# A change to a kernel

A Trainium2 kernel in raw Bass. Each change is traced through the code before it is run; then its result is given, and at the end why.

## The inputs

From the reference program:

~~~python
D_MODEL = 2048
BATCH = 1
SEQ = 128
DEPTH = 1
DEC_BATCH = 1
DEC_SEQ = 256
PAST_LEN = 128
GRID_W = 64
N_HEADS = 16
N_KV_HEADS = 4
HEAD_DIM = D_MODEL // N_HEADS
Q_WIDTH = N_HEADS * HEAD_DIM
KV_WIDTH = N_KV_HEADS * HEAD_DIM
HY_WIDTH = D_MODEL // 2
HY_SHORT_K = 3
HY_EMB_DIM = 33
HY_FILTER_HIDDEN = 64
HY_FAST_DECAY = 0.3
HY_SLOW_DECAY = 1.5
HY_DECAY_TARGET = 1e-2
N_BRANCH = 2
IN_WIDTH = Q_WIDTH + 2 * KV_WIDTH + 3 * HY_WIDTH + N_BRANCH * D_MODEL
N_EXPERTS = 16
EXPERT_FF = D_MODEL // 2
CAPACITY_FACTOR = 2
Q_BLOCK = 128
ROPE_THETA = 10000.0
NORM_EPS = 1e-6
kernel_name = 'hybrid_diffusion_attn_hyena_ec_step'
~~~

The reference program's inputs, by name, type and shape:

~~~text
x_prompt: float32 [1, 128, 2048]
x_sample: float32 [1, 256, 2048]
cache_k_ctx: float32 [1, 1, 128, 4, 128]
cache_v_ctx: float32 [1, 1, 128, 4, 128]
c: float32 [1, 2048]
c_ctx: float32 [2048]
w_ada: float32 [1, 2048, 12288]
b_ada: float32 [1, 12288]
g_pre_mix: float32 [1, 2048]
g_post_mix: float32 [1, 2048]
g_pre_ffn: float32 [1, 2048]
g_post_ffn: float32 [1, 2048]
w_in: float32 [1, 2048, 10240]
q_norm_g: float32 [1, 128]
k_norm_g: float32 [1, 128]
w_attn_o: float32 [1, 2048, 2048]
hy_conv_w: float32 [1, 3, 3072]
hy_conv_b: float32 [1, 3072]
hy_f1_w: float32 [1, 33, 64]
hy_f1_b: float32 [1, 64]
hy_sin_freq: float32 [1, 64]
hy_f2_w: float32 [1, 64, 64]
hy_f2_b: float32 [1, 64]
hy_f3_w: float32 [1, 64, 2048]
hy_skip: float32 [1, 1024]
w_hy_o: float32 [1, 1024, 2048]
w_out: float32 [1, 2048, 2048]
w_router: float32 [1, 2048, 16]
w_exp_gate: float32 [1, 16, 2048, 1024]
w_exp_up: float32 [1, 16, 2048, 1024]
w_exp_down: float32 [1, 16, 1024, 2048]
~~~

## The kernel

This version passes the check below. Parts that the changes do not touch are left out, as marked.

~~~python
from contextlib import ExitStack
import math
import numpy as np
import concourse.bass as bass
from concourse import mybir
F32 = mybir.dt.float32
ALU = mybir.AluOpType
ACT = mybir.ActivationFunctionType
AX_X = mybir.AxisListType.X
ds = bass.ds
P = 128
D = 2048
KT = D // P
NC_ = 512
HK = 8
TC, TL = 128, 256
T = TC + TL
MT = T // P
SEG = ((0, TC), (TC, T))
# ... lines 20 to 25 left out
NE = 16
FF = D // 2
CAPC, CAPL = 2 * TC // NE, 2 * TL // NE
SLOTS = CAPC + CAPL
EPS = 1e-6
# ... lines 31 to 35 left out
PI_A = 6.28125
PI_B = float(np.float32(np.round((TWO_PI - PI_A) * 2 ** 20) / 2 ** 20))
PI_C = float(np.float32(TWO_PI - PI_A - PI_B))
# ... lines 39 to 44 stand in the diff
T_ID, T_SEL2, T_SEL16, T_SLOT = 0, 128, 130, 146
N_TABS = 178
def paired(k):
    return slice(2 * P * (k // 2) + k % 2, 2 * P * (k // 2 + 1), 2)
def build(nc, x_prompt, x_sample, cache_k, cache_v, cols, w_ada, w_in, qk_g, w_attn_o, f1_w, f_vec, f2_w,
# ... lines 50 to 52 left out
    with ctx:
        def sb(name, n):
            return ctx.enter_context(nc.sbuf_tensor(name, [P, n], F32))
        def sem(name):
            return ctx.enter_context(nc.semaphore(name))
        def view(t, off, *dims):
            n = int(np.prod(dims))
            v = t[:, off:off + n]
            if len(dims) == 1:
                return v
            names = "abcd"[:len(dims)]
            return v.rearrange(f"p ({' '.join(names)}) -> p {' '.join(names)}",
                               **{k: d for k, d in zip(names[1:], dims[1:])})
        ring_t = sb("ring", 4 * HK * NC_)
        RA, RB, RC = sb("RA", MT * D), sb("RB", MT * D), sb("RC", MT * D)
        RE, RF, RG = sb("RE", 2 * MT * D), sb("RF", 3072), sb("RG", 2048)
        KC = sb("KC", N_COLS + N_TABS)
        MODS = sb("MODS", 192 + 64 + 64)
        SM = sb("SM", 136)
        ring = view(ring_t, 0, 4, HK, NC_)
# ... lines 73 to 75 left out
        ident = KC[:, N_COLS + T_ID:N_COLS + T_ID + P]
        sel2 = KC[:, N_COLS + T_SEL2:N_COLS + T_SEL2 + 2]
        sel16 = KC[:, N_COLS + T_SEL16:N_COLS + T_SEL16 + 16]
        slot_no = KC[:, N_COLS + T_SLOT:N_COLS + T_SLOT + 32]
        mod = view(MODS, 0, 96, 2)
        amp = view(MODS, 192, 2, KT, 2)
        gout = view(MODS, 256, 2, KT, 2)
        spec = view(RA, 0, 3, 2, HYW)
        kT = view(RA, 0, NKV, T + PAST)
        prob, probT = view(RA, 2048, 2 * 384 + TC), view(RA, 2944, 896)
# ... lines 86 to 92 stand in the diff
        dft_t = view(RC, 3072, 2560)
        fwd_l, fwd_c = view(RC, 3072, 2, 2, TL), view(RC, 4096, 2, TC)
        inv_l, inv_c = view(RC, 4352, 2, 2, TL), view(RC, 5376, 2, TC)
        rope_t = view(RC, 5632, 2, 2, HD)
        mixT = view(RC, 0, KT, T)
        selG = view(RC, 0, MT, NE, P)
        facc = view(RC, 0, MT, D)
# ... lines 100 to 107 left out
        uN = view(RE, 9216, MT, HYW)
        kN, vN = view(RE, 3072, MT, KVW), view(RE, 4608, MT, KVW)
        q_at = ((RF, 0), (RE, 6144), (RE, 7680), (RE, 9216))
# ... lines 111 to 116 stand in the diff
        f_g = view(RE, 2 * D + P, MT, D)
        sq_scr = view(RF, 0, D)
        t_a, t_b = view(RF, 1536, NC_), view(RF, 2048, NC_)
        gain_b = view(RF, 2560, 2, HD)
        sig = [view(RG, 1024, T), view(RE, 11776, T)]
        selL = view(RF, 2048, 2, NE, CAPL)
        x_cur = view(RF, 0, KT, SLOTS)
        s_cur = view(RF, 768, T)
        hTe = view(RF, 1152, HK, SLOTS)
        rowbuf = view(RG, 0, NC_)
# ... lines 127 to 129 left out
        rot = view(RG, 1536, 2, 2, HD)
        wr = view(RG, 0, KT, 32)
        ones = view(RG, 512, P)
# ... lines 133 to 139 stand in the diff
        neghalf = view(SM, 124, 12)
        rstd = view(SM, 24, 12)
        rstd3 = view(SM, 24, MT, 4)
        mx = view(SM, 36, 2, 3)
        nb = view(SM, 42, 2, 3)
        rs = view(SM, 48, 2, 3)
        ri = view(SM, 54, 2, 3)
        aff = view(SM, 60, MT, NE)
# ... lines 148 to 155 stand in the diff
        blocks_used = sem("blocks_used")
        hy_tile, qkv_tile, gate_tile, proj_tile, wo_tile = (
            sem(n) for n in ("hy_tile", "qkv_tile", "gate_tile", "proj_tile", "wo_tile"))
        gate_read, mixed = sem("gate_read"), sem("mixed")
        piece_in = [sem(f"piece_in{j}") for j in range(8)]
        piece_used, gu_done, down_done = sem("piece_used"), sem("gu_done"), sem("down_done")
        small_in, x_in, filt_in, taps_in, dft_in, qk_in, cache_in, xres_in, wr_in = (
            sem(n) for n in ("small_in", "x_in", "filt_in", "taps_in", "dft_in", "qk_in", "cache_in", "xres_in", "wr_in"))
        out_done = sem("out_done")
        cond_ready, rows_copied, cols_done = sem("cond_ready"), sem("rows_copied"), sem("cols_done")
        sumsq1, ms1, rstd1, xn1 = sem("sumsq1"), sem("ms1"), sem("rstd1"), sem("xn1")
        tr1, tr1_copied = sem("tr1"), sem("tr1_copied")
        f_mm, f_arg, f_sin, f_taps, f_tapmm = (sem(n) for n in ("f_mm", "f_arg", "f_sin", "f_taps", "f_tapmm"))
        f_sumdiff, f_dft, f_spec_a, f_spec_v = (sem(n) for n in ("f_sumdiff", "f_dft", "f_spec_a", "f_spec_v"))
        mod1_read, conv_free, conv_mid = sem("mod1_read"), sem("conv_free"), sem("conv_mid")
        u_ready, u_tr, u_cp, u_dft, z_ready, z_inv, yh_done = (
            sem(n) for n in ("u_ready", "u_tr", "u_cp", "u_dft", "z_ready", "z_inv", "yh_done"))
        qkv_raw, q_ms, q_rstd, qk_done, v_done, rope_done = (
            sem(n) for n in ("qkv_raw", "q_ms", "q_rstd", "qk_done", "v_done", "rope_done"))
        at_trk, at_kT, at_trq, at_qT, at_s, at_max, at_exp, at_norm, at_trp, at_pa, at_pb, at_o, at_oc = (
# ... lines 176 to 190 stand in the diff
        sumsq4, ms4, rstd4, diag2_ready, g2_bc, g2_used, y_ready = (
            sem(n) for n in ("sumsq4", "ms4", "rstd4", "diag2_ready", "g2_bc", "g2_used", "y_ready"))
        B_HY = ADA_A // 2
        N_QKV = 4 * (B_HY + 6)
        N_GH = N_QKV + 24
        N_GA = N_GH + 12
        N_WO = N_GA + 24
# ... lines 198 to 205 left out
        def _(sp):
# ... lines 207 to 222 left out
            def half_block(n, w, h, c):
                sp.wait_ge(blocks_used, n - 3)
                sp.dma_start(ring[:, n % 4], block(w, h, c)).then_inc(landed[n % 4], 16)
            def two_tiles(n, w, c, s):
                sp.wait_ge(blocks_used, n - 3)
                sp.dma_start(wide[:, n % 4], columns_of(w, c, s)).then_inc(landed[n % 4], 16)
            for i in range(6):
                for h in range(2):
                    half_block(N_QKV + 4 * i + h, w_ada, h, 14 + i)
                for h in range(2):
                    half_block(N_QKV + 4 * i + 2 + h, w_in, h, QKV_ORDER[i])
            for c in range(4):
                two_tiles(N_GH + 3 * c, w_in, 16 + c, 0)
# ... lines 236 to 246 stand in the diff
            def gate_piece(w, e, i):
                return w[ds(e * D + i * 2 * P, 2 * P), :].rearrange("(p k) n -> p (k n)", k=2)
# ... lines 249 to 252 left out
            def expert(e, first=False, final=False):
# ... lines 254 to 283 left out
        def _(pe):
            mm, trp = nc.tensor.matmul, nc.tensor.transpose
            def ada(b, j0, rows_bank, n=None):
                for h in range(2):
                    if n is None:
                        pe.wait_ge(landed[j0 + h], b * 16 + 16)
                    else:
                        block_in(n + h)
                    for k in range(HK):
                        kk, g = h * HK + k, k % 4
                        last = mm(bank(rows_bank, p0=32 * g, p1=32 * g + 32), condS[:, kk, :],
                                  ring[:, j0 + h, k, :], start=kk < 4, stop=kk >= KT - 4)
                    last.then_inc(blocks_used, 1)
# ... lines 297 to 304 left out
            def block_in(n):
                pe.wait_ge(landed[n % 4], 16 * (n // 4) + 16)
# ... lines 307 to 319 left out
            def tokens(n, b0, lhs, free, free_at, done, then):
                for h in range(2):
                    block_in(n + h)
                    for m in range(MT):
                        if h == 0:
                            pe.wait_ge(free, free_at(m))
                        for k in range(HK):
                            last = mm(bank(b0 + m), lhs[:, h * HK + k, m * P:(m + 1) * P],
                                      ring[:, (n + h) % 4, k, :], start=(h == 0 and k == 0),
                                      stop=(h == 1 and k == HK - 1))
                        if m == MT - 1:
                            last.then_inc(blocks_used, 1)
                        elif h == 1:
                            last.then_inc(done, 1)
                        then(h, m)
# ... lines 335 to 524 left out
            def gate(n, t):
                block_in(n)
                if t > 0:
                    pe.wait_ge(gate_read, t)
                for k in range(KT):
                    last = mm(bank(F0, T), wide[:, n % 4, k, t % 2 * P:(t % 2 + 1) * P], hT[:, k, :],
                              start=k == 0, stop=k == KT - 1)
                last.then_inc(blocks_used if t % 2 else gate_tile, 1)
            pe.wait_ge(qkv_raw, 18)
            for t in range(KT):
# ... lines 535 to 543 left out
                if t > 0:
                    pe.wait_ge(mixed, t)
# ... lines 546 to 548 left out
                last.then_inc(blocks_used if j == 3 else proj_tile, 1)
            attend(NH - 1)
# ... lines 551 to 560 stand in the diff
                    last = mm(bank(F1, T), wide[:, pa % 4, k, j % 2 * P:(j % 2 + 1) * P],
                              qN[k // 4][:, k % 4, :, :].rearrange("p m d -> p (m d)"),
                              start=k == 0, stop=k == NH - 1)
                last.then_inc(blocks_used if j % 2 else proj_tile, 1)
                if j == 3:
                    ada_cols(20 + t // 4, 0)
            pe.wait_ge(mixed, 2 * KT)
            def broadcast_gates(n0, b0, one, ready, done, used):
                for n in (n0, n0 + 1):
                    pe.wait_ge(ready, n + 1)
# ... lines 571 to 601 stand in the diff
                last = trp(bank(4, P, m * P, p1=NE), aff[:, m, :], ident)
            last.then_inc(aff_tr, 1)
            pe.wait_ge(v_ready, 1)
# ... lines 605 to 631 stand in the diff
                    pe.wait_ge(e_yc, turn * 2 + (i - 1))
# ... lines 633 to 641 stand in the diff
                    else:
                        scatter(e, t // MT, t % MT, t)
                    if final and t < 4:
# ... lines 645 to 652 left out
                for i in range(KT // 2):
                    landing(2 * i)
# ... lines 655 to 660 stand in the diff
                                          xeT[:, kk, 0, :] if first else x_cur[:, kk, :],
                                          pieces[:, (2 * i + u) % 8, k * FF + n * NC_:k * FF + (n + 1) * NC_],
                                          start=kk == 0, stop=kk == KT - 1)
                            if kk == KT - 1:
                                last.then_inc(gu_done, 1)
                    if i < KT // 2 - 1:
# ... lines 667 to 672 stand in the diff
                for n in range(2):
                    pe.wait_ge(e_h, e * 2 + (n + 1))
# ... lines 675 to 699 left out
                for k in range(HK):
                    landing(16 + k)
                    for i in range(2):
                        for u in range(2):
                            last = mm(bank(2 + i, p0=64 * u, p1=64 * u + SLOTS), hTe[:, k, :],
                                      pieces[:, k, (2 * i + u) * NC_:(2 * i + u + 1) * NC_],
                                      start=k == 0, stop=k == HK - 1)
                        if k == HK - 1:
                            last.then_inc(down_done, 1)
# ... lines 709 to 715 stand in the diff
                scatter(NE, 1, m, MT + m)
        @blk.scalar
        def _(act):
            A = nc.scalar.activation
            act.dma_start(col, cols).then_inc(small_in, 16)
            act.dma_start(KC[:, N_COLS:N_COLS + N_TABS], tabs).then_inc(small_in, 16)
# ... lines 722 to 741 left out
            def rows(used, src_bank, dst):
                act.wait_ge(blocks_used, used)
                A(dst, bank(src_bank), ACT.Copy).then_inc(rows_copied, 1)
# ... lines 745 to 753 left out
            with act.Fori(0, 6) as i:
                act.wait_ge(cols_done, i + 8)
                rows(i * 4 + (4 * B_HY + 2), 7, rowbuf)
                for j in range(4):
# ... lines 758 to 761 left out
                    A(hyT[:, ds(i * 4 + j, 1), :], bank(j, T), ACT.Identity,
                      bias=col[:, ds(i * 4 + (C_CB + j), 1)],
                      scale=col[:, ds(i * 4 + (C_CW + 24 + j), 1)]).then_inc(conv_mid, 1)
# ... lines 765 to 819 left out
            def exponentials(h):
                act.wait_ge(at_max, h + 1)
                for t, (lo, hi) in enumerate(((0, 384), (384, 768), (768, 896))):
                    src = (bank(B_S[0], 384), bank(B_S[1], 384), bank(B_S[0], TC, 384))[t]
                    A(prob[:, lo:hi], src, ACT.Exp, bias=nb[:, h % 2, t:t + 1], scale=SCALE,
                      accum_out=rs[:, h % 2, t:t + 1])
# ... lines 826 to 830 left out
            def half_tanh(n, t):
                if t % 2:
                    act.wait_ge(blocks_used, n + 1)
                else:
                    act.wait_ge(gate_tile, t // 2 + 1)
                if t > 1:
                    act.wait_ge(mixed, t - 1)
                A(sig[t % 2], bank(F0, T), ACT.Tanh, scale=0.5).then_inc(gate_read, 1)
            for t in range(KT):
# ... lines 840 to 844 left out
                A(probT[:, 0:512], bank(B_P[0]), ACT.Copy).then_inc(at_pa, 1)
# ... lines 846 to 848 left out
            act.wait_ge(at_oc, NH)
            act.dma_start(res[:, 0, :], x_prompt).then_inc(xres_in, 16)
# ... lines 851 to 860 stand in the diff
                    if m < MT - 1:
                        act.wait_ge(wo_tile, 2 * q + m + 1)
                    else:
# ... lines 864 to 900 stand in the diff
                    A(act_s[0:SLOTS, :], bank(n, p1=SLOTS), ACT.Silu).then_inc(e_silu, 1)
                if first:
                    scatter_matrices(range(8, 12))
                for i in range(2):
                    act.wait_ge(down_done, e * 2 + (i + 1))
                    for u in range(2):
                        last = A(ye[64 * u:64 * u + SLOTS, i, :], bank(2 + i, p0=64 * u, p1=64 * u + SLOTS),
# ... lines 908 to 917 stand in the diff
                act.drain()
        @blk.gpsimd
        def _(pool):
            g_ = nc.gpsimd
            g_.memset(condS[:, :, :], 0.0).then_inc(cond_ready, 1)
            g_.memset(neghalf, -0.5)
            pool.drain()
            def inv_root(src_sem, n, cols_, done):
                pool.wait_ge(src_sem, n)
                g_.tensor_tensor(rstd[:, 0:cols_], ss[:, 0:cols_], neghalf[:, 0:cols_],
                                 ALU.pow).then_inc(done, 1)
            inv_root(ms1, 1, MT, rstd1)
            with pool.Fori(0, 5) as i:
                pool.wait_ge(q_ms, i + 1)
                g_.tensor_tensor(rstd, ss, neghalf, ALU.pow).then_inc(q_rstd, 1)
            pool.wait_ge(mod3_read, 1)
            g_.memset(wr[:, :, :], 0.0)
            g_.memset(ones, 1.0).then_inc(wr_zero, 1)
            pool.wait_ge(wr_zero, 1)
# ... lines 937 to 944 stand in the diff
                if not first:
                    pool.wait_ge(e_sc, e * 12)
                g_.tensor_copy(s_cur, scat[:, ds(e, 1), :].rearrange("p o t -> p (o t)")).then_inc(sc_st, 1)
            def next_inputs(e, first=False):
                if not first:
                    pool.wait_ge(gu_done, e * 2)
                g_.tensor_copy(x_cur[:, :, :], xeT[:, :, ds(e + 1, 1), :].rearrange("p k o s -> p k (o s)"))\
                    .then_inc(xe_st, 1)
            next_inputs(0, first=True)
# ... lines 954 to 960 stand in the diff
            g_.memset(ones2, 1.0).then_inc(wr_zero, 1)
            scatter_matrix(NE - 1)
            for m in range(MT):
                pool.wait_ge(ms4, m + 1)
                g_.tensor_tensor(rstd[:, m:m + 1], smx[:, m:m + 1], neghalf[:, m:m + 1],
                                 ALU.pow).then_inc(rstd4, 1)
        @blk.vector
        def _(dve):
            V = nc.vector
            ts_, tt, stt = V.tensor_scalar, V.tensor_tensor, V.scalar_tensor_tensor
            def mean_square(sem_in, n_in, cols_, width, done):
                dve.wait_ge(sem_in, n_in)
                ts_(ss[:, 0:cols_], ss[:, 0:cols_], 1.0 / width, EPS, ALU.mult, ALU.add).then_inc(done, 1)
# ... lines 974 to 1005 left out
            def modulate_a(i):
                dve.wait_ge(cols_done, 2 * i + 2)
                for part in (SHIFT1, SCALE1):
                    lo = part * KT + 4 * i
# ... lines 1010 to 1181 left out
            def merge(t):
                dve.wait_ge(gate_read, t + 1)
                if t < KT:
                    if t % 4 == 3:
                        dve.wait_ge(blocks_used, N_GH + 3 * (t // 4) + 3)
                    else:
                        dve.wait_ge(proj_tile, t - t // 4 + 1)
                    stt(out=mixT[:, t, :], in0=sig[t % 2], scalar=1.0, in1=bank(F1, T),
                        op0=ALU.add, op1=ALU.mult).then_inc(mixed, 1)
# ... lines 1191 to 1197 stand in the diff
                stt(out=s, in0=s, scalar=1.0, in1=bank(F1, T), op0=ALU.add, op1=ALU.mult)
                dve.drain()
                tt(mixT[:, u, :], mixT[:, u, :], s, ALU.add).then_inc(mixed, 1)
# ... lines 1201 to 1224 left out
            def gate_rows(which, dst, b0, ready, bc, used, n0=0, n1=8):
# ... lines 1226 to 1228 left out
                for n in range(n0, n1):
# ... lines 1230 to 1233 left out
                    if n + 2 < 8:
                        diagonals(which, n + 2, ready)
# ... lines 1236 to 1273 stand in the diff
            dve.drain()
            V.reciprocal(smx, smx)
            dve.drain()
            tt(aff[:, :, :], aff[:, :, :], over_experts(smx), ALU.mult).then_inc(aff_ready, 1)
            dve.wait_ge(aff_tr, 1)
# ... lines 1279 to 1290 left out
            dve.drain()
            tt(cum[0:NE, :], cum[0:NE, :], wk[0:NE, :], ALU.mult).then_inc(v_ready, 1)
# ... lines 1293 to 1305 stand in the diff
                    last = tt(selG[:, m, :, 64 * u + o:64 * u + o + n], s,
# ... lines 1307 to 1325 stand in the diff
            def products_to_columns(e, n):
                dve.wait_ge(e_htr, e * 2 + (n + 1))
                V.tensor_copy(hTe[:, 4 * n:4 * n + 4, :],
                              bank(2 + n, 4 * SLOTS).rearrange("p (k s) -> p k s", k=4)).then_inc(e_hT, 1)
            def gates(n):
                gate_rows(1, g2_rows, 2, diag2_ready, g2_bc, g2_used, n, n + 2)
            def expert(e, final=False):
                for t in range(4):
                    accumulate(e, t // MT, t % MT, t)
                    if final:
                        if t == 0:
                            dve.wait_ge(wr_zero, 2)
                        gates(2 * t)
                products(e, 0)
                products(e, 1)
                products_to_columns(e, 0)
                products_to_columns(e, 1)
                accumulate(e, 1, 1, 4)
                accumulate(e, 1, 2, 5)
            products(0, 0)
            products(0, 1)
# ... lines 1347 to 1353 stand in the diff
            expert(NE - 1, final=True)
            def finish(m):
                dve.wait_ge(rstd4, m + 1)
                stt(out=res[:, m, :], in0=f_g[:, m, :], scalar=rstd[:, m:m + 1], in1=res[:, m, :],
                    op0=ALU.mult, op1=ALU.add).then_inc(y_ready, 1)
            def last_sum(i, m):
                accumulate(NE, i, m, MT * i + m)
                dve.drain()
                for q in (2 * i, 2 * i + 1):
                    qs = slice(q * NC_, (q + 1) * NC_)
# ... lines 1364 to 1375 left out
def tables():
# ... lines 1377 to 1386 left out
    parts = []
# ... lines 1388 to 1401 left out
        lo, hi = math.log(1e-2) / 1.5, math.log(1e-2) / 0.3
# ... lines 1403 to 1456 left out
~~~

## The check

Each version is built for the chip and then run in the instruction-level simulator with its race detector on. The run must end, and the outputs must be finite and agree with the reference within bounds. A version can fail by a data race, a semaphore race, a deadlock, NaN or inf, wrong values, a read of memory that it has not written, or a refusal by the build. The simulator fills memory that was never written with NaN and refuses most reads of bytes that still belong to an earlier tile. The race detector takes semaphore waits and drains, with what follows from them, as order. Queue order serves between TensorE's matmuls and transposes, except in the row-tile case below; on another engine it does not order a compute instruction's write after an earlier compute instruction's read, whatever the distance. It also counts as data races, when nothing orders them, two engines on one PSUM bank and 32-partition quadrant, reads included; two matmuls from different row tiles of one tiling mode into one bank and quadrant; and two Pool instructions in which different Q7 cores both read or both write the same 16 partitions, the cores being counted from each operand's start partition. A wait on an engine's compute instruction covers its earlier compute instructions. Most reads of SBUF or PSUM bytes last written under another tensor's name are refused, padding included.

## Change 1, to the kernel above

~~~diff
--- before.py
+++ after.py
@@ -39,6 +39,8 @@
 PI_IN = 3.1415925
 ADA_A = 8
 PIECES, RELEASES = 24, 21
+NE1 = 6
+NE2 = NE - NE1
 SHIFT1, SCALE1, GATE1, SHIFT2, SCALE2, GATE2 = range(6)
 C_COND, C_BADA, C_GPRE1, C_GPOST1, C_GPRE2, C_GPOST2, C_CW, C_CB, C_SKIP = 0, 32, 128, 144, 160, 176, 192, 264, 288
 N_COLS = 296
@@ -86,7 +88,6 @@
         qT = view(RA, 3840, T)
         res = view(RA, 0, MT, D)
         hT = view(RB, 0, KT, T)
-        g_rows = view(RB, 0, 2, D)
         scat = view(RB, 0, NE, T)
         xn = view(RC, 0, MT, D)
         Z = view(RC, 0, 3, 2, NC_)
@@ -111,6 +112,10 @@
         qN = [view(t, off, 4, MT, HD) for t, off in q_at]
         kcN, vcN = view(RE, 10752, KVW), view(RE, 11264, KVW)
         mix = view(RE, 0, MT, D)
+        wr_amp = view(RE, 6144, 2, KT, 32)
+        wr_shift = view(RE, 7168, 2, KT, NE)
+        wr_sum, b_row = view(RE, 7680, 2 * NE), view(RE, 7712, 2, NE)
+        g_rows = view(RE, 8192, 2, D)
         xeT = view(RE, 0, KT, NE, SLOTS)
         g2_rows = view(RE, 0, 2, D)
         ones2 = view(RE, 2 * D, P)
@@ -133,7 +138,9 @@
         diag = view(RF, 2048, 2, NC_)
         lgr = view(RG, 512, T)
         selC = view(RG, 512, NE, CAPC)
-        aT, wk, cum = view(RG, 896, T), view(RG, 1280, T), view(RG, 1664, T)
+        sel1L, sel1C = view(RG, 768, 2, NE1 * CAPL), view(RG, 768 + 2 * NE1 * CAPL, NE1 * CAPC)
+        sel2C = view(KC, 0, NE2 * CAPC)
+        wk, cum = view(RG, 1280, T), view(RG, 1664, T)
         act_s, h_s = view(RF, 1536, NC_), view(RG, 0, 2, NC_)
         ye = view(RG, 1024, 2, NC_)
         ss = view(SM, 0, 12)
@@ -148,8 +155,10 @@
         vsel = view(SM, 0, MT, NE)
         smx = view(SM, 108, MT)
         m8 = view(SM, 112, 8)
+        rstd_r, ss_r = view(SM, 48, MT), view(SM, 51, MT)
         PS = ctx.enter_context(nc.psum_tensor("PS", [P, 8, 512], F32))
         F0, F1, B_Q, B_S, B_P, B_O = 3, 4, 5, (0, 1), (2, 7), 6
+        B_T = (0, 1, 6, 7)
         def bank(b, n=512, off=0, p0=0, p1=P):
             return PS[p0:p1, b, off:off + n]
         landed = [sem(f"landed{j}") for j in range(4)]
@@ -176,15 +185,16 @@
             sem(n) for n in ("at_trk", "at_kT", "at_trq", "at_qT", "at_s", "at_max", "at_exp", "at_norm",
                              "at_trp", "at_pa", "at_pb", "at_o", "at_oc"))
         mod2_read, mod3_read = sem("mod2_read"), sem("mod3_read")
-        wo_cp, ms2, rstd2, diag_ready, g_bc, g_used = (
-            sem(n) for n in ("wo_cp", "ms2", "rstd2", "diag_ready", "g_bc", "g_used"))
-        res_ready, sumsq3, ms3, rstd3s, xn2, tr2, tr2_v, tr2_a = (
-            sem(n) for n in ("res_ready", "sumsq3", "ms3", "rstd3s", "xn2", "tr2", "tr2_v", "tr2_a"))
-        wr_zero, lg_mm, lg_cp, lg_nat, lg_sub, lg_exp, aff_ready, aff_tr, v_ready, v_tr, sel_ready = (
-            sem(n) for n in ("wr_zero", "lg_mm", "lg_cp", "lg_nat", "lg_sub", "lg_exp", "aff_ready", "aff_tr",
-                             "v_ready", "v_tr", "sel_ready"))
-        gat_l, gat_c, gat_lv, gat_ca = (sem(n) for n in ("gat_l", "gat_c", "gat_lv", "gat_ca"))
-        sg_ready, sg_tr, sg_cp = sem("sg_ready"), sem("sg_tr"), sem("sg_cp")
+        wo_mul, ms2, rstd2, diag_ready, g_bc, g_used = (
+            sem(n) for n in ("wo_mul", "ms2", "rstd2", "diag_ready", "g_bc", "g_used"))
+        wr_zero, wr_split, b_mm, b_copied = (sem(n) for n in ("wr_zero", "wr_split", "b_mm", "b_copied"))
+        res_ready, sumsq3, sumsq_r, ms3, rstd3s, tr2, tr2_v, tr2_a = (
+            sem(n) for n in ("res_ready", "sumsq3", "sumsq_r", "ms3", "rstd3s", "tr2", "tr2_v", "tr2_a"))
+        lg_mm, lg_cp, lg_nat, lg_sub, lg_exp, aff_ready, aff_tr, v_ready, v_tr, sel_ready, sel2_ready = (
+            sem(n) for n in ("lg_mm", "lg_cp", "lg_nat", "lg_sub", "lg_exp", "aff_ready", "aff_tr",
+                             "v_ready", "v_tr", "sel_ready", "sel2_ready"))
+        gat, gat_lv, gat_ca, gat2, gat2_a = (sem(n) for n in ("gat", "gat_lv", "gat_ca", "gat2", "gat2_a"))
+        selg_zero, sg_ready, sg_tr, sg_cp = (sem(n) for n in ("selg_zero", "sg_ready", "sg_tr", "sg_cp"))
         facc_zero, xe_st, sc_st, e_silu, e_h, e_htr, e_hT, e_yc, e_sc, e_acc = (
             sem(n) for n in ("facc_zero", "xe_st", "sc_st", "e_silu", "e_h", "e_htr", "e_hT", "e_yc", "e_sc",
                              "e_acc"))
@@ -236,11 +246,12 @@
                 two_tiles(N_GH + 3 * c + 1, w_in, 16 + c, 1)
                 half_block(N_GH + 3 * c + 2, w_hy_o, 0, c)
             for c in range(4):
-                for h in range(2):
-                    half_block(N_GA + 6 * c + h, w_ada, h, 20 + c)
                 for g in range(2):
-                    two_tiles(N_GA + 6 * c + 2 + 2 * g, w_in, 12 + c, g)
-                    two_tiles(N_GA + 6 * c + 3 + 2 * g, w_attn_o, c, g)
+                    two_tiles(N_GA + 6 * c + 4 * g, w_in, 12 + c, g)
+                    two_tiles(N_GA + 6 * c + 4 * g + 1, w_attn_o, c, g)
+                    if g == 0:
+                        for h in range(2):
+                            half_block(N_GA + 6 * c + 2 + h, w_ada, h, 20 + c)
             for c in range(4):
                 for h in range(2):
                     half_block(N_WO + 2 * c + h, w_out, h, c)
@@ -551,10 +562,10 @@
             pe.wait_ge(at_oc, NH)
             for t in range(KT):
                 n, j = N_GA + 6 * (t // 4), t % 4
-                if j == 0:
-                    ada(0, n % 4, 7, n)
-                gate(n + 2 + j // 2 * 2, KT + t)
-                pa = n + 3 + j // 2 * 2
+                if j == 2:
+                    ada(0, (n + 2) % 4, 7, n + 2)
+                gate(n + j // 2 * 4, KT + t)
+                pa = n + 1 + j // 2 * 4
                 block_in(pa)
                 pe.wait_ge(mixed, KT + t)
                 for k in range(NH):
@@ -571,31 +582,58 @@
                     if n >= 2:
                         pe.wait_ge(used, n - 1)
                     mm(bank(b0 + n % 2), one, diag[:, n % 2, :], start=True, stop=True).then_inc(done, 1)
+            def tile_columns(m):
+                for c in range(4):
+                    pe.wait_ge(res_ready, 4 * m + c + 1)
+                    if m > 0:
+                        pe.wait_ge(tr2_a, 4 * (m - 1) + c + 1)
+                    elif c >= 2:
+                        pe.wait_ge(b_copied, 1)
+                    for j in range(4):
+                        last = trp(bank(B_T[c], P, j * P), res[:, m, paired(4 * c + j)], ident)
+                    last.then_inc(tr2, 1)
+            def tile_logits(m):
+                pe.wait_ge(tr2_a, min(4 * m + 4, 10))
+                if m == 2:
+                    pe.wait_ge(tr2_v, 2)
+                for k in range(KT):
+                    g = k % 4
+                    last = mm(bank(2, P, m * P, p0=32 * g, p1=32 * g + 32), wr_amp[:, min(m, 1), k, :],
+                              hT[:, k, m * P:(m + 1) * P], start=k < 4, stop=k >= KT - 4)
+                last.then_inc(lg_mm, 1)
             def beside_out(q, h, m):
                 if q < 2 and m == MT - 1:
                     broadcast_gates(4 * q + 2 * h, 6, ones, diag_ready, g_bc, g_used)
+                if q == 2 and h == 0 and m == MT - 1:
+                    pe.wait_ge(wr_split, 2)
+                    pe.wait_ge(g_used, 8)
+                    mm(bank(6, 2 * NE), ones, wr_sum, start=True, stop=True).then_inc(b_mm, 1)
+                if q == 3 and h == 1 and m == 1:
+                    tile_columns(0)
             for q in range(4):
-                tokens(N_WO + 2 * q, 3 * (q % 2), mixT, mixed if q < 2 else wo_cp,
-                       lambda m: 2 * KT if q < 2 else 3 * (q - 2) + m + 1,
-                       wo_tile, lambda h, m: beside_out(q, h, m))
-            pe.wait_ge(xn2, MT)
-            for k in range(KT):
-                if k >= 4:
-                    pe.wait_ge(tr2_v if k % 2 == 0 else tr2_a, k // 2 - 1)
-                for m in range(MT):
-                    last = trp(bank(k % 4, P, m * P), xn[:, m, paired(k)], ident)
-                last.then_inc(tr2, 1)
-            pe.wait_ge(wr_in, 32)
-            pe.wait_ge(tr2_v, KT // 2)
-            pe.wait_ge(tr2_a, KT // 2)
-            for k in range(KT):
-                g = k % 4
-                last = mm(bank(4, T, p0=32 * g, p1=32 * g + 32), wr[:, k, :], hT[:, k, :],
-                          start=k < 4, stop=k >= KT - 4)
-            last.then_inc(lg_mm, 1)
+                for h in range(2):
+                    n = N_WO + 2 * q + h
+                    block_in(n)
+                    for m in range(MT):
+                        if h == 0 and q >= 2:
+                            pe.wait_ge(sumsq3, 3 * (q - 2) + m + 1)
+                            pe.wait_ge(wo_mul, 3 * (q - 2) + m + 1)
+                        for k in range(HK):
+                            last = mm(bank(3 * (q % 2) + m), mixT[:, h * HK + k, m * P:(m + 1) * P],
+                                      ring[:, n % 4, k, :], start=(h == 0 and k == 0), stop=(h == 1 and k == HK - 1))
+                        if m == MT - 1:
+                            last.then_inc(blocks_used, 1)
+                        elif h == 1:
+                            last.then_inc(wo_tile, 1)
+                        beside_out(q, h, m)
+            tile_columns(1)
+            tile_logits(0)
+            tile_columns(2)
+            tile_logits(1)
+            tile_logits(2)
             pe.wait_ge(lg_cp, 1)
             for m in range(MT):
-                last = mm(bank(5, NE, m * NE), lgr[:, m * P:(m + 1) * P], sel16, start=True, stop=True)
+                last = mm(bank(3, NE, m * NE), lgr[:, m * P:(m + 1) * P], sel16, start=True, stop=True)
             last.then_inc(lg_nat, 1)
             pe.wait_ge(aff_ready, 1)
             for m in range(MT):
@@ -605,27 +643,35 @@
             for m in range(MT):
                 last = trp(bank(5, NE, m * NE), cum[0:NE, m * P:(m + 1) * P], ident[0:NE, 0:NE])
             last.then_inc(v_tr, 1)
-            pe.wait_ge(sel_ready, 1)
-            for k in range(KT):
+            def gather(k):
                 if k >= 2:
                     pe.wait_ge(gat_lv, k - 1)
                     pe.wait_ge(gat_ca, k - 1)
-                kk = paired(k)
-                mm(bank(2 + k % 2, NE * CAPC), xn[:, 0, kk], selC[:, :, :], start=True,
-                   stop=True).then_inc(gat_c, 1)
+                b, kk, n = 4 + k % 2, paired(k), NE1 * CAPL
                 for t in range(2):
-                    last = mm(bank(k % 2), xn[:, 1 + t, kk], selL[:, t, :, :], start=t == 0, stop=t == 1)
-                last.then_inc(gat_l, 1)
-            pe.wait_ge(gat_lv, KT)
-            pe.wait_ge(gat_ca, KT)
+                    mm(bank(b, n), res[:, 1 + t, kk], sel1L[:, t, :], start=t == 0, stop=t == 1)
+                mm(bank(b, NE1 * CAPC, n), res[:, 0, kk], sel1C, start=True, stop=True).then_inc(gat, 1)
+            def gather_rest(k):
+                if k == 0:
+                    pe.wait_ge(sel2_ready, 3)
+                    pe.wait_ge(sg_cp, 12)
+                else:
+                    pe.wait_ge(gat2_a, k)
+                kk, n = paired(k), NE2 * CAPL
+                for t in range(2):
+                    mm(bank(7, n), res[:, 1 + t, kk], selL[:, t, NE1:NE, :], start=t == 0, stop=t == 1)
+                mm(bank(7, NE2 * CAPC, n), res[:, 0, kk], sel2C, start=True, stop=True).then_inc(gat2, 1)
+            pe.wait_ge(sel_ready, 3)
+            gather(0)
+            gather(1)
             def scatter_matrices(t):
                 for n in (2 * t, 2 * t + 1):
                     m, q = n // 4, n % 4
                     pe.wait_ge(sg_ready, m + 1)
-                    if n >= 4:
-                        pe.wait_ge(sg_cp, n - 3)
+                    if n >= 2:
+                        pe.wait_ge(sg_cp, n - 1)
                     for j in range(4):
-                        last = trp(bank(4 + n % 4, P, j * P), selG[:, m, 4 * q + j, :], ident)
+                        last = trp(bank(6 + n % 2, P, j * P), selG[:, m, 4 * q + j, :], ident)
                     last.then_inc(sg_tr, 1)
             def scatter(turn, i, m, t):
                 if m == 0:
@@ -633,9 +679,9 @@
                 for u in range(2):
                     n = 2 * t + u
                     pe.wait_ge(e_acc, turn * 12 + (n - 11))
-                    mm(bank(4 + n % 4), s_cur[64 * u:64 * u + SLOTS, m * P:(m + 1) * P],
+                    mm(bank(4 + n % 3), s_cur[64 * u:64 * u + SLOTS, m * P:(m + 1) * P],
                        ye[64 * u:64 * u + SLOTS, i, :], start=True, stop=True).then_inc(e_sc, 1)
-            def expert(e, first=False, final=False):
+            def expert(e, first=False, final=False, rest=False):
                 def beside(t):
                     if first:
                         scatter_matrices(t)
@@ -655,6 +701,11 @@
                     landing(2 * i + 1)
                     for k in range(2):
                         kk = 2 * i + k
+                        if first:
+                            if kk + 2 < KT:
+                                gather(kk + 2)
+                            pe.wait_ge(gat_lv, kk + 1)
+                            pe.wait_ge(gat_ca, kk + 1)
                         for n in range(2):
                             for u in range(2):
                                 last = mm(bank(n, p0=64 * u, p1=64 * u + SLOTS),
@@ -667,6 +718,8 @@
                         last.then_inc(piece_used, 2)
                     if i % 2 == 1:
                         beside(i // 2)
+                        if rest:
+                            gather_rest(4 * (e - 1) + i // 2)
                 if final:
                     pe.wait_ge(g2_used, 8)
                 beside(4)
@@ -709,7 +762,9 @@
                     if k < HK - 1:
                         last.then_inc(piece_used, 1)
             expert(0, first=True)
-            with pe.Fori(1, NE - 1) as e:
+            for e in range(1, 5):
+                expert(e, rest=True)
+            with pe.Fori(5, NE - 1) as e:
                 expert(e)
             expert(NE - 1, final=True)
             for m in range(MT):
@@ -851,10 +906,19 @@
             act.dma_start(res[:, 1:3, :], x_sample.rearrange("(m p) d -> p m d", p=P)).then_inc(xres_in, 16)
             for t in range(KT):
                 n = N_GA + 6 * (t // 4)
-                if t % 4 == 0:
+                half_tanh(n + t % 4 // 2 * 4, KT + t)
+                if t % 4 == 2:
                     act.wait_ge(cols_done, 20 + t // 4)
-                    rows(n + 2, 7, rowbuf)
-                half_tanh(n + 2 + t % 4 // 2 * 2, KT + t)
+                    rows(n + 4, 7, rowbuf)
+            def row_squares(m):
+                act.wait_ge(res_ready, 4 * m + 4)
+                A(sq_scr, res[:, m, :], ACT.Square, accum_out=ss_r[:, m:m + 1]).then_inc(sumsq_r, 1)
+                act.drain()
+            def columns_copy(m, parts):
+                for c in range(parts):
+                    act.wait_ge(tr2, 4 * m + c + 1)
+                    A(hT[:, 4 * c:4 * c + 4, m * P:(m + 1) * P], bank(B_T[c]).rearrange("p (k t) -> p k t", k=4),
+                      ACT.Copy).then_inc(tr2_a, 1)
             act.wait_ge(out_done, 32)
             for q in range(4):
                 for m in range(MT):
@@ -864,37 +928,46 @@
                         act.wait_ge(blocks_used, N_WO + 2 * q + 2)
                     A(sq_scr[:, 0:NC_], bank(3 * (q % 2) + m), ACT.Square,
                       accum_out=ss[:, 4 * m + q:4 * m + q + 1]).then_inc(sumsq3, 1)
-                    A(mix[:, m, q * NC_:(q + 1) * NC_], bank(3 * (q % 2) + m), ACT.Copy).then_inc(wo_cp, 1)
                     act.drain()
-            act.wait_ge(rstd2, 1)
-            for m in range(MT):
-                act.wait_ge(res_ready, m + 1)
-                A(sq_scr, res[:, m, :], ACT.Square, accum_out=ss[:, m:m + 1]).then_inc(sumsq3, 1)
-                act.drain()
-            for k in range(1, KT, 2):
-                act.wait_ge(tr2, k + 1)
-                for c, (lo, hi) in enumerate(SEG):
-                    last = A(hT[:, k, lo:hi], bank(k % 4, hi - lo, lo), ACT.Identity,
-                             bias=mod[:, SHIFT2 * KT + k, c:c + 1], scale=amp[:, 1, k, c:c + 1])
-                last.then_inc(tr2_a, 1)
-            act.wait_ge(lg_mm, 1)
-            A(lgr, bank(4, T), ACT.Copy).then_inc(lg_cp, 1)
+                    if q == 3 and m < 2:
+                        row_squares(m)
+                    if q == 3 and m > 0:
+                        columns_copy(m - 1, 4)
+            columns_copy(2, 2)
+            row_squares(2)
+            act.wait_ge(lg_mm, MT)
+            A(lgr, bank(2, T), ACT.Copy).then_inc(lg_cp, 1)
             act.wait_ge(lg_sub, 1)
             A(aff[:, :, :], aff[:, :, :], ACT.Exp).then_inc(lg_exp, 1)
-            for k in range(KT):
-                act.wait_ge(gat_c, k + 1)
-                A(xeT[:, k, :, CAPL:SLOTS], bank(2 + k % 2, NE * CAPC).rearrange("p (e s) -> p e s", e=NE),
+            def gathered(k):
+                act.wait_ge(gat, k + 1)
+                A(xeT[:, k, 0:NE1, CAPL:SLOTS],
+                  bank(4 + k % 2, NE1 * CAPC, NE1 * CAPL).rearrange("p (e s) -> p e s", e=NE1),
                   ACT.Identity, bias=mod[:, SHIFT2 * KT + k, 0:1], scale=amp[:, 1, k, 0:1]).then_inc(gat_ca, 1)
+            def gathered_rest(k):
+                act.wait_ge(gat2, k + 1)
+                A(xeT[:, k, NE1:NE, 0:CAPL], bank(7, NE2 * CAPL).rearrange("p (e s) -> p e s", e=NE2),
+                  ACT.Identity, bias=mod[:, SHIFT2 * KT + k, 1:2], scale=amp[:, 1, k, 1:2])
+                A(xeT[:, k, NE1:NE, CAPL:SLOTS],
+                  bank(7, NE2 * CAPC, NE2 * CAPL).rearrange("p (e s) -> p e s", e=NE2),
+                  ACT.Identity, bias=mod[:, SHIFT2 * KT + k, 0:1], scale=amp[:, 1, k, 0:1]).then_inc(gat2_a, 1)
             def scatter_matrices(parts):
                 for n in parts:
                     act.wait_ge(sg_tr, n + 1)
                     m, q = n // 4, n % 4
                     A(scat[:, 4 * q:4 * q + 4, m * P:(m + 1) * P],
-                      bank(4 + n % 4).rearrange("p (j t) -> p j t", j=4), ACT.Copy).then_inc(sg_cp, 1)
-            def expert(e, first=False):
+                      bank(6 + n % 2).rearrange("p (j t) -> p j t", j=4), ACT.Copy).then_inc(sg_cp, 1)
+            def expert(e, first=False, rest=False):
+                if first:
+                    for k in range(KT):
+                        gathered(k)
+                        if k % 4 == 1 and k > 1:
+                            scatter_matrices(range(k // 2 - 2, k // 2))
+                    scatter_matrices(range(6, 8))
+                if rest:
+                    for k in range(4):
+                        gathered_rest(4 * (e - 1) + k)
                 for n in range(2):
-                    if first:
-                        scatter_matrices(range(4 * n, 4 * n + 4))
                     act.wait_ge(gu_done, e * 2 + (n + 1))
                     if n:
                         act.wait_ge(e_h, e * 2 + 1)
@@ -908,10 +981,12 @@
                                  ACT.Copy)
                     last.then_inc(e_yc, 1)
             expert(0, first=True)
-            with act.Fori(1, NE) as e:
+            for e in range(1, 5):
+                expert(e, rest=True)
+            with act.Fori(5, NE) as e:
                 expert(e)
             for n in range(4 * MT):
-                act.wait_ge(e_acc, 4 + 12 * (NE - 1) + n + 1)
+                act.wait_ge(e_acc, 3 + 12 * (NE - 1) + n + 1)
                 m, q = n // 2 % MT, 2 * (n // (2 * MT)) + n % 2
                 A(act_s, facc[:, m, q * NC_:(q + 1) * NC_], ACT.Square,
                   accum_out=ss[:, 4 * m + q:4 * m + q + 1]).then_inc(sumsq4, 1)
@@ -937,8 +1012,12 @@
             for j in range(2):
                 pool.dma_start(wr.rearrange("p (c j) e -> p c j e", j=2)[:, :, j, 0:NE],
                                w_router.rearrange("(c p j) e -> p c j e", p=P, j=2)[:, :, j, :]).then_inc(wr_in, 16)
-            inv_root(ms2, 1, MT, rstd2)
-            inv_root(ms3, 1, MT, rstd3s)
+            for m in range(MT):
+                pool.wait_ge(ms2, m + 1)
+                g_.tensor_tensor(rstd[:, m:m + 1], smx[:, m:m + 1], neghalf[:, m:m + 1], ALU.pow).then_inc(rstd2, 1)
+            pool.wait_ge(ms3, 1)
+            g_.tensor_tensor(rstd_r, ss_r, neghalf[:, 0:MT], ALU.pow).then_inc(rstd3s, 1)
+            g_.memset(selG[:, :, :, :], 0.0).then_inc(selg_zero, 1)
             pool.wait_ge(gat_lv, KT)
             pool.wait_ge(gat_ca, KT)
             def scatter_matrix(e, first=False):
@@ -954,7 +1033,11 @@
             pool.wait_ge(sg_cp, 12)
             scatter_matrix(0, first=True)
             g_.memset(facc[:, :, :], 0.0).then_inc(facc_zero, 1)
-            with pool.Fori(1, NE - 1) as e:
+            with pool.Fori(1, 5) as e:
+                scatter_matrix(e)
+                next_inputs(e)
+            pool.wait_ge(gat2_a, KT)
+            with pool.Fori(5, NE - 1) as e:
                 scatter_matrix(e)
                 next_inputs(e)
             pool.drain()
@@ -1191,7 +1274,7 @@
                     return
                 u = t - KT
                 if u % 2:
-                    dve.wait_ge(blocks_used, N_GA + 6 * (u // 4) + 4 + u % 4 // 2 * 2)
+                    dve.wait_ge(blocks_used, N_GA + 6 * (u // 4) + 2 + u % 4 // 2 * 4)
                 else:
                     dve.wait_ge(proj_tile, 12 + u // 2 + 1)
                 s = sig[t % 2]
@@ -1236,38 +1319,60 @@
                 dve.drain()
             dve.wait_ge(wr_zero, 1)
             gate_rows(0, g_rows, 6, diag_ready, g_bc, g_used)
-            for q in range(4):
+            dve.wait_ge(wr_in, 32)
+            for c in range(2):
+                tt(wr_amp[:, c, :, :], wr[:, :, :], amp[:, 1, :, c].unsqueeze(2).to_broadcast([P, KT, 32]), ALU.mult)
+                tt(wr_shift[:, c, :, :], wr[:, :, 0:NE],
+                   mod[:, SHIFT2 * KT:(SHIFT2 + 1) * KT, c].unsqueeze(2).to_broadcast([P, KT, NE]), ALU.mult)
+            dve.drain()
+            for c in range(2):
+                V.tensor_reduce(wr_sum[:, c * NE:(c + 1) * NE], wr_shift[:, c, :, :].rearrange("p k e -> p e k"),
+                                AX_X, ALU.add).then_inc(wr_split, 1)
+            def gated_out(q, m):
+                if m < MT - 1:
+                    dve.wait_ge(wo_tile, 2 * q + m + 1)
+                else:
+                    dve.wait_ge(blocks_used, N_WO + 2 * q + 2)
                 qs = slice(q * NC_, (q + 1) * NC_)
+                tt(mix[:, m, qs], bank(3 * (q % 2) + m), g_rows[:, min(m, 1), qs], ALU.mult).then_inc(wo_mul, 1)
+            def residual(m):
+                dve.wait_ge(sumsq3, 3 * MT + m + 1)
+                V.tensor_reduce(smx[:, m:m + 1], ss[:, 4 * m:4 * m + 4], AX_X, ALU.add)
+                dve.drain()
+                ts_(smx[:, m:m + 1], smx[:, m:m + 1], 0.25 / D, EPS, ALU.mult, ALU.add).then_inc(ms2, 1)
+                dve.wait_ge(rstd2, m + 1)
+                for c in range(4):
+                    cs = slice(c * NC_, (c + 1) * NC_)
+                    stt(out=res[:, m, cs], in0=mix[:, m, cs], scalar=rstd[:, m:m + 1], in1=res[:, m, cs],
+                        op0=ALU.mult, op1=ALU.add).then_inc(res_ready, 1)
+            for q in range(2):
                 for m in range(MT):
-                    dve.wait_ge(wo_cp, 3 * q + m + 1)
-                    tt(mix[:, m, qs], mix[:, m, qs], g_rows[:, min(m, 1), qs], ALU.mult)
-            dve.wait_ge(sumsq3, 4 * MT)
-            V.tensor_reduce(smx, ss.rearrange("p (m q) -> p m q", q=4), AX_X, ALU.add)
-            dve.drain()
-            ts_(ss[:, 0:MT], smx, 0.25 / D, EPS, ALU.mult, ALU.add).then_inc(ms2, 1)
-            dve.wait_ge(rstd2, 1)
+                    gated_out(q, m)
+            dve.wait_ge(b_mm, 1)
+            V.tensor_copy(b_row[:, :, :], bank(6, 2 * NE).rearrange("p (c e) -> p c e", c=2)).then_inc(b_copied, 1)
+            for m in range(MT):
+                gated_out(2, m)
             dve.wait_ge(xres_in, 32)
             for m in range(MT):
-                stt(out=res[:, m, :], in0=mix[:, m, :], scalar=rstd[:, m:m + 1], in1=res[:, m, :],
-                    op0=ALU.mult, op1=ALU.add).then_inc(res_ready, 1)
-            dve.drain()
-            mean_square(sumsq3, 5 * MT, MT, D, ms3)
+                gated_out(3, m)
+                residual(m)
+            for c in range(2, 4):
+                dve.wait_ge(tr2, 8 + c + 1)
+                V.tensor_copy(hT[:, 4 * c:4 * c + 4, 2 * P:3 * P], bank(B_T[c]).rearrange("p (k t) -> p k t", k=4))\
+                    .then_inc(tr2_v, 1)
+            dve.wait_ge(sumsq_r, MT)
+            ts_(ss_r, ss_r, 1.0 / D, EPS, ALU.mult, ALU.add).then_inc(ms3, 1)
             dve.wait_ge(rstd3s, 1)
+            dve.wait_ge(lg_nat, 1)
             for m in range(MT):
-                ts_(xn[:, m, :], res[:, m, :], rstd[:, m:m + 1], None, ALU.mult).then_inc(xn2, 1)
-            for k in range(0, KT, 2):
-                dve.wait_ge(tr2, k + 1)
-                for c, (lo, hi) in enumerate(SEG):
-                    last = ts_(hT[:, k, lo:hi], bank(k % 4, hi - lo, lo), amp[:, 1, k, c:c + 1],
-                               mod[:, SHIFT2 * KT + k, c:c + 1], ALU.mult, ALU.add)
-                last.then_inc(tr2_v, 1)
-            dve.wait_ge(lg_nat, 1)
-            lg = PS[:, 5, 0:MT * NE].rearrange("p (m e) -> p m e", e=NE)
+                stt(out=aff[:, m, :], in0=PS[:, 3, m * NE:(m + 1) * NE], scalar=rstd_r[:, m:m + 1],
+                    in1=b_row[:, min(m, 1), :], op0=ALU.mult, op1=ALU.add)
+            dve.drain()
             def over_experts(v):
                 return v.unsqueeze(2).to_broadcast([P, MT, NE])
-            V.tensor_reduce(smx, lg, AX_X, ALU.max)
-            dve.drain()
-            tt(aff[:, :, :], lg, over_experts(smx), ALU.subtract).then_inc(lg_sub, 1)
+            V.tensor_reduce(smx, aff[:, :, :], AX_X, ALU.max)
+            dve.drain()
+            tt(aff[:, :, :], aff[:, :, :], over_experts(smx), ALU.subtract).then_inc(lg_sub, 1)
             dve.wait_ge(lg_exp, 1)
             dve.drain()
             V.tensor_reduce(smx, aff[:, :, :], AX_X, ALU.add)
@@ -1293,13 +1398,21 @@
             dve.wait_ge(v_tr, 1)
             V.tensor_copy(vsel[:, :, :], PS[:, 5, 0:MT * NE].rearrange("p (m e) -> p m e", e=NE))
             dve.drain()
-            tt(selC[:, :, :], vsel[:, 0, :].unsqueeze(2).to_broadcast([P, NE, CAPC]),
-               slot_no[:, 0:CAPC].unsqueeze(1).to_broadcast([P, NE, CAPC]), ALU.is_equal)
-            for t in range(2):
-                last = tt(selL[:, t, :, :], vsel[:, 1 + t, :].unsqueeze(2).to_broadcast([P, NE, CAPL]),
-                          slot_no.unsqueeze(1).to_broadcast([P, NE, CAPL]), ALU.is_equal)
-            dve.drain()
-            V.memset(SM[:, 121:122], 0.0).then_inc(sel_ready, 1)
+            def selection(e0, e1):
+                n = e1 - e0
+                tt(selC[:, e0:e1, :], vsel[:, 0, e0:e1].unsqueeze(2).to_broadcast([P, n, CAPC]),
+                   slot_no[:, 0:CAPC].unsqueeze(1).to_broadcast([P, n, CAPC]), ALU.is_equal)
+                for t in range(2):
+                    tt(selL[:, t, e0:e1, :], vsel[:, 1 + t, e0:e1].unsqueeze(2).to_broadcast([P, n, CAPL]),
+                       slot_no.unsqueeze(1).to_broadcast([P, n, CAPL]), ALU.is_equal)
+                dve.drain()
+            def normalised(e0, e1, to_c, to_l, ready):
+                ts_(to_c, selC[:, e0:e1, :].rearrange("p e s -> p (e s)"), rstd_r[:, 0:1], None, ALU.mult).then_inc(ready, 1)
+                for t in range(2):
+                    ts_(to_l(t), selL[:, t, e0:e1, :].rearrange("p e s -> p (e s)"), rstd_r[:, 1 + t:2 + t], None,
+                        ALU.mult).then_inc(ready, 1)
+            selection(0, NE1)
+            normalised(0, NE1, sel1C, lambda t: sel1L[:, t, :], sel_ready)
             def gated(m):
                 s, o, n = (selC[:, :, :], CAPL, CAPC) if m == 0 else (selL[:, m - 1, :, :], 0, CAPL)
                 for u in range(2):
@@ -1307,19 +1420,22 @@
                               aff[:, m, :].unsqueeze(2).to_broadcast([P, NE, n]), ALU.mult)
                 last.then_inc(sg_ready, 1)
             for k in range(KT):
-                dve.wait_ge(gat_l, k + 1)
-                ts_(xeT[:, k, :, 0:CAPL], bank(k % 2).rearrange("p (e s) -> p e s", e=NE), amp[:, 1, k, 1:2],
-                    mod[:, SHIFT2 * KT + k, 1:2], ALU.mult, ALU.add).then_inc(gat_lv, 1)
-            V.memset(selG[:, :, :, :], 0.0)
-            dve.drain()
-            for m in range(MT):
-                gated(m)
+                dve.wait_ge(gat, k + 1)
+                ts_(xeT[:, k, 0:NE1, 0:CAPL], bank(4 + k % 2, NE1 * CAPL).rearrange("p (e s) -> p e s", e=NE1),
+                    amp[:, 1, k, 1:2], mod[:, SHIFT2 * KT + k, 1:2], ALU.mult, ALU.add).then_inc(gat_lv, 1)
+                if k == 1:
+                    selection(NE1, NE)
+                    dve.wait_ge(selg_zero, 1)
+                if k in (1, 7, 13):
+                    gated(k // 6)
+            dve.drain()
+            normalised(NE1, NE, sel2C, lambda t: selL[:, t, NE1:NE, :].rearrange("p e s -> p (e s)"), sel2_ready)
             def accumulate(turn, i, m, t):
                 for u in range(2):
                     n = 2 * t + u
                     q = slice((2 * i + u) * NC_, (2 * i + u + 1) * NC_)
                     dve.wait_ge(e_sc, turn * 12 + (n - 11))
-                    tt(facc[:, m, q], facc[:, m, q], bank(4 + n % 4), ALU.add).then_inc(e_acc, 1)
+                    tt(facc[:, m, q], facc[:, m, q], bank(4 + n % 3), ALU.add).then_inc(e_acc, 1)
             def products(e, n):
                 dve.wait_ge(e_silu, e * 2 + (n + 1))
                 tt(h_s[0:SLOTS, n, :], act_s[0:SLOTS, :], bank(n, p0=64, p1=64 + SLOTS), ALU.mult).then_inc(e_h, 1)
@@ -1347,7 +1463,7 @@
             products_to_columns(0, 0)
             products_to_columns(0, 1)
             dve.wait_ge(sg_cp, 12)
-            V.memset(SM[:, 121:122], 0.0).then_inc(e_acc, 4)
+            V.memset(SM[:, 121:122], 0.0).then_inc(e_acc, 3)
             dve.wait_ge(facc_zero, 1)
             with dve.Fori(1, NE - 1) as e:
                 expert(e)
~~~

### Trace

**1. Hunks in order.**
- Constants: `NE1 = 6`, `NE2 = 10`.
- Views: `g_rows` moves from RB to RE 8192. New `wr_amp`, `wr_shift`, `wr_sum`, `b_row` at RE 6144 to 7744. New `sel1L`, `sel1C` in RG, `sel2C` in KC 0..160, `rstd_r`/`ss_r` in SM 48..54, `B_T = (0, 1, 6, 7)`.
- Semaphores: `wo_cp` becomes `wo_mul`, and `gat_l`/`gat_c` become one `gat`. New `sumsq_r`, `b_mm`, `sel2_ready`, `gat2`, `selg_zero` and others.
- SP and PE: within each group of six blocks, the ada pair moves to positions 2 and 3.
- PE: output projection inlined, router transposes per token tile, raw logits in bank 2, natural logits in bank 3, gathers in banks 4/5 and 7, scatters in banks 4..6.
- ACT: `row_squares`, `columns_copy`, `gathered`, `gathered_rest`; the copy into `mix` is removed.
- Pool: per-tile `rstd2`, `selG` zeroed here, loop split at 5.
- DVE: `gated_out` reads PSUM directly; `residual` per tile; selection in two parts; `gat` loop; e_acc seed 3.

**2. Reordered ada blocks.** For c=0 the SP loads gate at N_GA, out at +1, ada at +2 and +3, gate at +4, out at +5. PE at j=0,1 uses `gate(n)` and `pa=n+1`. At j=2 it runs `ada(..., n+2)`, then gate n+4, pa n+5. Merge at u=1 waits for N_GA+2 and at u=3 for N_GA+6, which are the counts after blocks +1 and +5. ACT `rows(n + 4, ...)` waits for ada's second release, n+4. The orders match, so nothing blocks.

**3. New views.** `sel1L` takes RG 768..1152 (2·192) and `sel1C` 1152..1248, while `wk` starts at 1280. `sel2C` covers KC 0..160 and ends just where C_GPRE2 begins. `wr_amp` takes 1024 columns, 6144..7168; `wr_shift` 512, to 7680; `wr_sum` 32, to 7712; `b_row` 32, to 7744. `g_rows` runs 8192..12288, the end of RE. `mix` ends at 6144. These do not overlap each other.

**4. Output projection, first trip (q=0, m=0).** PE fills bank 0 and, with h=1, does `last.then_inc(wo_tile, 1)`. Who reads bank 0 next?
- ACT: `act.wait_ge(wo_tile, 2 * q + m + 1)`, so wo_tile ≥ 1, then `A(sq_scr[:, 0:NC_], bank(3 * (q % 2) + m), ACT.Square, ...).then_inc(sumsq3, 1)`.
- DVE: `dve.wait_ge(wo_tile, 2 * q + m + 1)`, again ≥ 1, then `tt(mix[:, m, qs], bank(3 * (q % 2) + m), g_rows[...], ALU.mult).then_inc(wo_mul, 1)`.

Does either engine wait for the other's read? `gated_out` has no wait on `sumsq3`. The ACT loop has none on `wo_mul`. Earlier waits are `out_done` on ACT and `wr_in`, `g_bc` on DVE, which say nothing about the ACT square. Both accesses cover bank 0, partitions 0..127. Before the change ACT made both the square and the copy, and DVE read only `mix`.

**5. Can a later chain order the pair?** PE waits for `sumsq3` and `wo_mul`, each ≥ 1, before q=2 m=0 refills bank 0. That orders both reads before the refill, but not one read against the other. Middle trip q=1, m=1: bank 4, both wait for wo_tile ≥ 4, same shape. Last trip q=3, m=2: bank 5, both wait for blocks_used ≥ N_WO+8. `residual(2)` waits for sumsq3 ≥ 12 only after `gated_out(3, 2)` was issued. For q=3, m=1, DVE waited in `residual(0)` for sumsq3 ≥ 10, which does not cover ACT's eleventh square. The pair stays unordered. The Trainium skill's PSUM page says two different engines on one bank and quadrant collide, ScalarE read with VectorE read included, so both being reads gives no protection.

**6. Gather, k=0.** PE writes bank 4 columns 0..192 from the L selection and 192..288 from C, then increments `gat` to 1. ACT `act.wait_ge(gat, k + 1)` reads bank 4 at offset 192. DVE `dve.wait_ge(gat, k + 1)` reads bank 4 columns 0..192. Disjoint columns of one bank are still one bank and quadrant. PE waits for both `gat_lv` and `gat_ca`, which again orders neither reader against the other. k=7 (bank 5) and k=15 (bank 5) repeat this. It is a second case of the same fault.

**7. Accumulation flags in the gather.** L's two matmuls open and close before C's `start=True` clears the bank's bits. The finished L data stays, so the values hold.

**8. Progress through q=3.** PE q=3 h=1 m=0 sets wo_tile 7; DVE `gated_out(3,0)`, ACT squares (sumsq3=10), Pool gives rstd2=1, DVE sets res_ready 1..4. PE's `tile_columns(0)` needs res_ready 1..4 and b_copied, which DVE issued before q=2. ACT `row_squares(1)` needs res_ready 8, following sumsq3=11, already issued. `columns_copy(1, 4)` comes after the square that gives sumsq3=12, so `residual(2)` is not held. `tile_logits(2)` waits for tr2_a 10 and tr2_v 2: 4+4+2 ACT copies and 2 DVE copies. No cycle appears.

**9. Scatter counts.** Twelve scatters rotate over three banks, 4..6, with waits `turn*12 + n - 11`. The seed is 3, so the first use at turn 1, n=0 waits for e_acc ≥ 1; n=3 waits for 4 = seed plus one accumulate of bank 4. The tail wait `3 + 12*(NE-1) + n + 1` agrees with the seed.

**10. `gather_rest` and `h_s`.** `products(0, 1)` writes RG 512..1024 over `selC`, which `normalised` read. ACT's second silu waits for e_h ≥ 1, covering the earlier DVE reads, and e_silu ≥ 2 carries that back. Bank 7 in `gather_rest` is read only by ACT, and PE waits for `gat2_a`. This later path is clean on its printed lines.

**11. Weighing.** Steps 4 and 6 give two places where ACT and DVE read one PSUM bank and all four quadrants after the same PE increment, with no edge between them. The first is met in the output projection, at q=0, m=0, and does not depend on schedule for its lack of order. No build refusal, hang or earlier fault was found in the printed lines. The forecast is a data race by PSUM bank conflict, first at the square against `gated_out`.

Verdict before the run: it fails with a data race (chance of passing: 4 in 100).

### Result

The version failed with a data race.

~~~text
PsumBankConflict: PSUM bank conflict (core 0): DVE READ(PS) and the earlier Activation READ(PS) both use PSUM bank 0, partitions 0-31, and nothing orders them: the earlier instruction is Activation instruction #231 and engine DVE is only synchronized with Activation instructions through #230.
Prior Instruction I-5522 : ACT Activation wait:S[wo_tile]>=1 out=[dt.float32@RF_set:[[3072, 128], [1, 512]], dt.float32@SM_set:[[136, 128], [1, 1]]] in=[dt.float32@PS_set:[[4096, 128], [1, 512]], 0, 1, 0] func=ActivationFunctionType.Square  update:S[sumsq3]++1
Current Instruction I-7075 : DVE TensorTensor wait:S[wo_tile]>=1 out=[dt.float32@RE_set:[[12288, 128], [1, 512]]] in=[dt.float32@PS_set:[[4096, 128], [1, 512]], dt.float32@RE_set+8192:[[12288, 128], [1, 512]]] op=AluOpType.mult  update:S[wo_mul]++1
~~~

## Trying a fix

Step 4 found this: Activation #231 is the Square of `bank(0)`, I-7075 the multiply in `gated_out(0, 0)`, and both wait only for `wo_tile` 1. One reader must follow the other. Step 6's pair on banks 4 and 5 has the same slip and needs the same cure.

~~~diff
--- before.py
+++ after.py
@@ -941,5 +941,5 @@
             A(aff[:, :, :], aff[:, :, :], ACT.Exp).then_inc(lg_exp, 1)
             def gathered(k):
-                act.wait_ge(gat, k + 1)
+                act.wait_ge(gat_lv, k + 1)
                 A(xeT[:, k, 0:NE1, CAPL:SLOTS],
                   bank(4 + k % 2, NE1 * CAPC, NE1 * CAPL).rearrange("p (e s) -> p e s", e=NE1),
@@ -1330,8 +1330,5 @@
                                 AX_X, ALU.add).then_inc(wr_split, 1)
             def gated_out(q, m):
-                if m < MT - 1:
-                    dve.wait_ge(wo_tile, 2 * q + m + 1)
-                else:
-                    dve.wait_ge(blocks_used, N_WO + 2 * q + 2)
+                dve.wait_ge(sumsq3, 3 * q + m + 1)
                 qs = slice(q * NC_, (q + 1) * NC_)
                 tt(mix[:, m, qs], bank(3 * (q % 2) + m), g_rows[:, min(m, 1), qs], ALU.mult).then_inc(wo_mul, 1)
~~~

Square number 3q+m+1 follows the matmuls and now precedes the multiply; in the gather, `gat_lv` puts the DVE read before the ACT read. Square 12 needs `res_ready` 8 and `tr2` 4, both available before `gated_out(3, 2)`, and the DVE gather loop never waits for ACT's copy of the same k, so no cycle appears. The remaining risk is a fault in the later or left-out code that this race hid. Chance of passing: 77 in 100.

The patched version passed the check.

The pass bears out the cause named in step 4: each of the two pairs now has one reader waiting for the other, so the patch cures the fault. It gives up the overlap of the two reads, and the printed lines show no other place to mend. The hunk for step 6's pair was never run alone, so its need is not proven by a run, and the patched version was not run on a chip.

## Why change 1 failed

The deciding rule comes from the check's text, and the Trainium skill's PSUM page agrees: two engines may not use one bank and quadrant at once, reads included. Before the change, neither pair existed. ACT made both reads of the output projection's banks. In the gather, DVE read banks 0 and 1 and ACT read banks 2 and 3, while the new `gather` puts both parts in one bank.

A chip would be harmed too (not run). That page measured ScalarE-read with VectorE-read as `PSUM_COLLISION` with mostly wrong data when they overlap, and here one increment frees both readers.

The trace in hindsight. The forecast was right, and by the true cause. Step 4 decided it, and step 5 correctly denied that the refill waits help. The failing run settles the first pair only. Step 6's pair, ACT and DVE both released by `gat` onto bank 4 or 5, was not reached by that run. The patched version orders it with `gat_lv` and passes. Step 10 speaks of `selC` only. `h_s` ends at RG 1024 and so also covers `sel1L` from 768, a buffer that the step left untested.

To carry over. When a change lets two engines read one PSUM bank and quadrant, by moving a read to another engine or by putting two results in one bank, check that one read is ordered after the other. Waits by the next writer on both readers, or disjoint columns of one bank, do not order the two reads.
